# A change to a kernel

A Trainium2 kernel in raw Bass. Each change is traced through the code before it is run; then its result is given, and at the end why.

## The inputs

From the reference program:

~~~python
D_MODEL = 1024
BATCH = 1
SEQ = 256
DEPTH = 2
HEAD_DIM = 64
DIFF_HEADS = 4
DIFF_VDIM = 2 * HEAD_DIM
SB_HEADS = 8
DIFF_WIDTH = DIFF_HEADS * DIFF_VDIM
SB_WIDTH = SB_HEADS * HEAD_DIM
MIX_WIDTH = DIFF_WIDTH + SB_WIDTH
DIFF_QK = DIFF_HEADS * 2 * HEAD_DIM
SB_QK = SB_HEADS * HEAD_DIM
IN_WIDTH = 2 * DIFF_QK + DIFF_WIDTH + 2 * SB_QK + SB_WIDTH
Q_BLOCK = 128
PEER_HEADS = 8
N_KEYS = 128
N_EXPERTS = N_KEYS * N_KEYS
PEER_TOPK = 16
HALF_Q = 128
QUERY_DIM = 2 * HALF_Q
TOKEN_CHUNK = 128
DEEPNORM_ALPHA = (2.0 * DEPTH) ** 0.25
DEEPNORM_BETA = (8.0 * DEPTH) ** -0.25
LN_EPS = 1e-5
RMS_EPS = 1e-5
DH = 64
QBLK = 128
NSA_HEADS = 8
NSA_GROUPS = 2
NSA_R = NSA_HEADS // NSA_GROUPS
L_CMP = 32
D_CMP = 16
CMP_HIDDEN = 128
L_SLC = 64
N_SEL = 8
WINDOW = 512
MLA_HEADS = 4
MLA_NOPE = 64
MLA_ROPE = 32
MLA_V = 64
MLA_Q_LORA = 384
MLA_KV_LORA = 128
ROPE_THETA = 10000.0
FOX_HEADS = 4
XA_HEADS = 4
MEM_LEN = 256
D_FF = 4 * D_MODEL
T5_BUCKETS = 32
T5_MAX_DIST = 128
NEG = -1e30
def setup_inputs(seed=0):
    out = dict(first_inputs(seed))
    for name, value in second_inputs(seed + 1).items():
        if name != "x":
            out[name + "_2"] = value
    return out
def setup_inputs(seed=0):
    import zlib
    import numpy as np
    out = dict(_drawn_inputs(seed))
    spreads = {}
    factors = {'lam_q2': 3.022,
     'subln_g': 4.596,
     'cmp_pe_2': 7.113,
     'mla_q_norm_2': 8.0,
     'mla_kv_norm_2': 8.0}
    for name, (base, spread) in spreads.items():
        noise = np.random.default_rng([zlib.crc32(name.encode()), seed]).standard_normal(out[name].shape)
        drawn = base * np.exp(spread * noise) if base else spread * noise
        out[name] = __import__('jax').numpy.asarray(drawn.astype(out[name].dtype))
    for name, factor in factors.items():
        out[name] = (out[name] * factor).astype(out[name].dtype)
    return out
~~~

## The kernel

This version passes the check below. Parts that the changes do not touch are left out, as marked.

~~~python
import itertools
import math
from contextlib import ExitStack
import numpy as np
import concourse.bass as bass
from concourse import mybir
F32 = mybir.dt.float32
F32R = mybir.dt.float32r
U32 = mybir.dt.uint32
ALU = mybir.AluOpType
ACT = mybir.ActivationFunctionType
AX = mybir.AxisListType
P = 128
SEQ, D = 256, 1024
TT = SEQ // P
KC = D // P
LAYERS = 2
SLOTS = 4
TILE = 2048
NEG = -1e30
ALPHA = (2.0 * LAYERS) ** 0.25
HD = 64
# ... lines 23 to 32 left out
A_TILES = A_LN2 + 1
# ... lines 34 to 50 left out
B_TILES = B_LN3 + 1
assert A_TILES % SLOTS == 0 and B_TILES % SLOTS == 0
ALL_TILES = LAYERS * (A_TILES + B_TILES)
BLK = 16
GATES = SEQ * P // 2
BF16 = mybir.dt.bfloat16
ARENA = GATES + BLK * 512 + 2 * TILE + 2 * KC * SEQ + 2 * (P + 4 * P // 2) * 4
EARLY = 10
# ... lines 59 to 62 left out
CONST = {}
# ... lines 64 to 70 left out
N_CMP = 15
A_LAM, A_SUBG, A_LINI, A_LOUT, A_GB = 0, 256, 257, 258, 260
B_UQ, B_UKV, B_W2, B_PE, B_QN, B_KVN, B_BF, B_GB = 0, 1152, 1664, 1792, 1856, 1859, 1860, 1864
UNITS_A = 8
NSA_U, MLA_U, FOX_U, XA_U = 16, 4, 4, 4
UNITS_B = NSA_U + MLA_U + FOX_U + XA_U
def rings(base, turn):
    return 16 * (base + turn + 1)
class Steps:
    def __init__(self, eng, sem, start, per_layer, layer):
        self.eng, self.sem, self.n = eng, sem, 0
        self.start, self.per_layer, self.layer = start, per_layer, layer
    def after(self, ins):
        self.n += 1
        ins.then_inc(self.sem, 1)
        self.eng.wait_ge(self.sem, self.layer * self.per_layer + (self.start + self.n))
# ... lines 87 to 89 left out
def program(nc, stream, x_in, consts, table, scratch, out):
    ctx = ExitStack()
    with ctx:
        def sb(name, shape, dt=F32):
            return ctx.enter_context(nc.sbuf_tensor(name, shape, dt))
        def sem(name):
            return ctx.enter_context(nc.semaphore(name))
# ... lines 97 to 115 left out
        ps = [ctx.enter_context(nc.psum_tensor(f"ps{i}", [P, 512], F32)) for i in range(8)]
# ... lines 117 to 138 left out
        at = [0]
        def room(n, start=None):
            if start is not None:
                at[0] = start
            at[0] += n
            assert at[0] <= ARENA
            return arena[:, at[0] - n:at[0]]
# ... lines 146 to 151 left out
        slot_full = [sem(f"slot_full{s}") for s in range(SLOTS)]
        tile_done = sem("tile_done")
        small_read = sem("small_read")
        loaded = sem("loaded")
        ln_var, ln_std, ln_x = sem("ln_var"), sem("ln_std"), sem("ln_x")
        acc_first, ln_half = sem("acc_first"), sem("ln_half")
        xt_mm, xt_ready = sem("xt_mm"), sem("xt_ready")
        dve_step = sem("dve_step")
        stored = sem("stored")
        PA, PB = A_TILES // SLOTS, B_TILES // SLOTS
        def arrived(eng, block, l, k, i=0):
            base = l * PA if block == 1 else l * PB + LAYERS * PA
            eng.wait_ge(slot_full[k % SLOTS], (base + i + (k // SLOTS + 1)) * 16)
        def finished(eng, block, l, k, i=0):
            base = l * A_TILES if block == 1 else l * B_TILES + LAYERS * A_TILES
            eng.wait_ge(tile_done, base + 4 * i + (k + 2))
# ... lines 168 to 180 left out
        def up_tokens(w, src, bank, n=256):
# ... lines 182 to 194 left out
        def down_by_tokens(tiles, first, ready=None):
# ... lines 196 to 224 left out
        def norm_read(pe, n):
            pe.wait_ge(ln_x, n * TT + TT)
# ... lines 227 to 237 left out
        def act_turned(act, m, tt, first, last, which=None):
            for c in range(first, last):
                if c % 4 == 0:
                    act.wait_ge(xt_mm, m * 4 + (2 * tt + c // 4 + 1))
                to, src = xT[:, c, tt * P:(tt + 1) * P], ps[4 + 2 * tt + c // 4][:, c % 4 * P:(c % 4 + 1) * P]
# ... lines 243 to 269 left out
        def dve_norm(dve, step, n, block, l, k, added):
# ... lines 271 to 300 left out
            for tt in range(TT):
                dve.wait_ge(xt_mm, 4 * n + (4 + 2 * tt + 2))
                last = nc.vector.tensor_tensor(x[:, tt, :], x[:, tt, :], slot(k)[:, 0:D], ALU.mult)
# ... lines 304 to 310 stand in the diff
            def score(u):
# ... lines 312 to 324 stand in the diff
                    pe.wait_ge(pt_ev, base + u)
                for m in range(units[u]["turned"]):
                    for kt in range(units[u]["keys"] // P):
# ... lines 328 to 330 left out
            for u in range(2 if banks is None else len(units)):
# ... lines 332 to 334 left out
            for u in range(len(units)):
                turn(u)
                if u + 2 < len(units) and banks is None:
# ... lines 338 to 340 left out
                pe.wait_ge(pt_ev, base + (u + 1))
                for m in range(2):
                    last = values(units[u], m, PT[:, u % 2, m, :, :])
                last.then_inc(pv_mm, 1)
                if fill is not None:
                    fill(u, 1)
        def act_units(act, base, units, fill_out=None, after=None, banks=None):
            def exps(u):
                act.wait_ge(sm_max, base + (u + 1))
                if u >= 2:
                    act.wait_ge(pt_mm, base + (u - 1))
                klen = units[u]["keys"]
# ... lines 353 to 358 left out
            for u in range(len(units)):
# ... lines 360 to 363 left out
                act.wait_ge(pt_mm, base + (u + 1))
                if u >= 2:
                    act.wait_ge(pv_mm, base + (u - 1))
                n, maps = units[u]["keys"] // P, units[u]["turned"]
                nc.scalar.activation(PT[:, u % 2, 0:maps, 0:n, :],
                                     ps[6][:, :].rearrange("p (m k q) -> p m k q", m=2, k=2)[:, 0:maps, 0:n, :],
                                     ACT.Copy).then_inc(pt_ev, 1)
                if after is not None:
                    after(u)
        def dve_units(dve, step, base, units, scale_probs, after=None, banks=None):
            def bias(u):
                w = units[u]
                klen = w["keys"]
                dve.wait_ge(sc_mm, base + (u + 1))
                if u >= 2:
                    dve.wait_ge(sm_exp, base + (u - 1))
# ... lines 380 to 396 left out
            for u in range(len(units)):
                if u + 1 < len(units):
                    bias(u + 1)
                dve.wait_ge(sm_exp, base + (u + 1))
                step.after(nc.vector.reciprocal(rsum[:, u % 2, :], total[:, u % 2, :]))
                scale_probs(units[u], u, step).then_inc(sm_p, 1)
                if after is not None:
                    after(u)
        def plain_scale(unit, u, step):
            klen = unit["keys"]
            if unit["gate"] is not None:
                step.after(nc.vector.tensor_tensor(rsum[:, u % 2, :], rsum[:, u % 2, :], unit["gate"], ALU.mult))
            for m in range(2):
                e = E[:, u % 2, m, 0:klen]
# ... lines 411 to 413 left out
        qk = room(16 * SEQ, 0).rearrange("p (b n) -> p b n", b=16)
        vt = room(TT * 1024).rearrange("p (t n) -> p t n", t=TT)
        S = room(1024).rearrange("p (u m k) -> p u m k", u=2, m=2)
        E = room(1024).rearrange("p (u m k) -> p u m k", u=2, m=2)
        PT = room(1024).rearrange("p (u m k q) -> p u m k q", u=2, m=2, k=2)
        shared_top = at[0]
# ... lines 420 to 422 left out
        sb_z, sb_l = (room(8 * 384).rearrange("p (h n) -> p h n", h=8) for _ in range(2))
        sb_w = room(768).rearrange("p (u n) -> p u n", u=2)
        smA = room(512)
# ... lines 426 to 431 stand in the diff
        sc = room(TT * 16 * P).rearrange("p (t h n) -> p t h n", t=TT, h=16)
        sc2 = room(4 * P).rearrange("p (h n) -> p h n", h=4)
        top = room(TT * 256).rearrange("p (t h n) -> p t h n", t=TT, h=16)
# ... lines 435 to 450 left out
        keys = room(TILE, GATES + BLK * 512 + 2 * TILE + 2 * KC * SEQ)
        proj_ev = sem("proj_ev")
        lam_sum, lam_exp = sem("lam_sum"), sem("lam_exp")
        o_copied, ms_ready, ms_root, o_scaled, ot_mm, mix_ready = (
            sem(n) for n in ("o_copied", "ms_ready", "ms_root", "o_scaled", "ot_mm", "mix_ready"))
        z_mm, z_kept, z_abs, z_exp, z_log, z_fail = (
            sem(n) for n in ("z_mm", "z_kept", "z_abs", "z_exp", "z_log", "z_fail"))
        z_sum, z_exp_in, z_w, z_pv, z_out = (sem(n) for n in ("z_sum", "z_exp_in", "z_w", "z_pv", "z_out"))
        keys_ready, wq_ev, key_mm, key_ev = sem("keys_ready"), sem("wq_ev"), sem("key_mm"), sem("key_ev")
        g_diff, g_exp, chosen_ready, sel_mm, sel_ev = (
            sem(n) for n in ("g_diff", "g_exp", "chosen_ready", "sel_mm", "sel_ev"))
        hot_ready, hot_mm, gate_ev = sem("hot_ready"), sem("hot_mm"), sem("gate_ev")
        u_act, u_prod, wh_ready, u_w = sem("u_act"), sem("u_prod"), sem("wh_ready"), sem("u_w")
        hi_ready, lo_ready, xh_ready, xl_ready = sem("hi_ready"), sem("lo_ready"), sem("xh_ready"), sem("xl_ready")
        hot_rows = sem("hot_rows")
        eh_ready, el_ready = sem("eh_ready"), sem("el_ready")
# ... lines 467 to 469 left out
        early_h = [nc.alloc_sbuf_tensor_at(f"early_h{b}", [P, TILE], F32R,
                                           offset=arena_at + 4 * (GATES + BLK * 512 + (b - 1) * TILE)) for b in range(3)]
# ... lines 472 to 475 left out
        for qt in range(TT):
            for h in range(4):
                off = 0 if qt else P
# ... lines 479 to 488 stand in the diff
            n = w["keys"] // P
            for kt in range(n):
                diff_values.last = nc.tensor.matmul(ps[w["qt"]][:, w["h"] * P:(w["h"] + 1) * P], pt[:, kt, :],
# ... lines 492 to 494 left out
        def diff_scale(unit, u, step):
            klen = unit["keys"]
            e = E[:, u % 2, :, 0:klen]
# ... lines 498 to 587 left out
        def act_high_half(act, k, j, hf):
            n = slice(1024 * hf, 1024 * hf + 1024)
            nc.scalar.activation(tile_h[:, j % 2, n], slot(k + j)[:, n], ACT.Copy).then_inc(hi_ready, 1)
# ... lines 591 to 595 left out
        def act_high(act, block, l, k, i, j, free=False):
# ... lines 597 to 599 left out
            for hf in range(2):
                n = slice(1024 * hf, 1024 * hf + 1024)
                nc.scalar.activation(tile_h[:, j % 2, n], slot(k + j)[:, n], ACT.Copy).then_inc(hi_ready, 1)
# ... lines 603 to 619 left out
        def act_down_block(act, block, l, k, g, func, between=None, begun=False):
            def part(i, first):
                for j in range(4):
# ... lines 623 to 627 left out
                    nc.scalar.activation(w_hl[j % 2][:, 0, :], hbuf[:, bass.ds(4 * i + j, 1), :].rearrange("p o n -> p (o n)"),
                                         ACT.Copy).then_inc(wh_ready, 1)
# ... lines 630 to 665 left out
        def act_split_x(act):
            nc.scalar.activation(x_h[:, :, :], xT[:, :, :], ACT.Copy).then_inc(xh_ready, 1)
# ... lines 668 to 683 left out
        def act_early_high(act, l, n):
# ... lines 685 to 688 left out
            for hf in range(2):
                part = slice(1024 * hf, 1024 * hf + 1024)
                nc.scalar.activation(early_h[n % 3][:, part], slot(k)[:, part], ACT.Copy).then_inc(eh_ready, 1)
# ... lines 692 to 699 left out
        GROUPS = SEQ // 8
# ... lines 701 to 706 left out
        def pe_block1(pe, l):
# ... lines 708 to 714 left out
            for j in range(1, 6):
                if 2 <= j < 4:
                    pe.wait_ge(proj_ev, l * 12 + (j - 1))
                pe_project(pe, "features" if j < 4 else "tokens", A_PROJ, l * SPLIT_A - 1, j,
                           first_bank(j)).then_inc(tile_done, 1)
            pe.wait_ge(proj_ev, l * 12 + 4)
# ... lines 721 to 724 left out
            def proj_ahead():
                pe.wait_ge(proj_ev, l * 12 + 6)
                proj_run(0, FILL_LEAD)
            def proj_run(at, end):
                for n, m in (divmod(a, 16) for a in range(at, end)):
                    j, (c, fb) = 6 + n, divmod(m, 2)
                    if m == 0 and n >= 3:
                        pe.wait_ge(proj_ev, l * 12 + 6 + (n - 2))
# ... lines 733 to 735 left out
                    part_, out = slice(fb * P, (fb + 1) * P), ps[(7, 2, 3)[n % 3]][:, fb * SEQ:(fb + 1) * SEQ]
                    three = ((wh[:, c, part_], x_h[:, c, :]), (wh[:, c, part_], x_l[:, c, :]),
                             (wl[:, c, part_], x_h[:, c, :]))
                    for i, (lhs, rhs) in enumerate(three):
                        last = nc.tensor.matmul(out, lhs, rhs, start=(m == 0 and i == 0),
                                                stop=(c == KC - 1 and i == 2), skip_group_check=True)
                    if m == 15:
                        last.then_inc(tile_done, 1)
            pe_units(pe, l * UNITS_A, diff_units, diff_scores, diff_values, proj_piece, proj_ahead)
            pe.wait_ge(pt_ev, l * UNITS_A + UNITS_A)
            pe.wait_ge(proj_ev, l * 12 + 10)
            def sb_scores(h):
                part = slice(64 * (h % 2), 64 * (h % 2) + 64)
                q, kk = 8 + h // 2, 12 + h // 2
                bank = ps[4 + h % 4]
                if h >= 4:
                    pe.wait_ge(z_kept, l * 8 + (h - 3))
                nc.tensor.matmul(bank[:, 0:SEQ], qk[part, kk, 0:P], qk[part, q, :], start=True, stop=True)
                nc.tensor.matmul(bank[:, SEQ:SEQ + P], qk[part, kk, P:SEQ], qk[part, q, P:SEQ],
                                 start=True, stop=True).then_inc(z_mm, 1)
            def sb_sums(h):
# ... lines 757 to 759 left out
                f, bank = sb_l[:, h, :], ps[4 + h % 2]
                nc.tensor.matmul(bank[:, 0:SEQ], tri, f[:, 0:SEQ], start=True, stop=False)
                nc.tensor.matmul(bank[:, P:SEQ], ones, f[:, SEQ:SEQ + P], start=False, stop=True)
                nc.tensor.matmul(bank[:, SEQ:SEQ + P], tri, f[:, SEQ:SEQ + P], start=True,
                                 stop=True).then_inc(z_sum, 1)
            def sb_values(h):
                pe.wait_ge(z_w, l * 8 + (h + 1))
                bank = ps[6 + h // 2 % 2]
# ... lines 768 to 798 left out
            pe.wait_ge(proj_ev, l * 12 + 12)
# ... lines 800 to 865 left out
            def gate_rows(base, n, b):
                pe.wait_ge(hot_ready, base + n + (b + 1))
                pe.wait_ge(gate_ev, base + n + (b + 1))
# ... lines 869 to 873 left out
            base = l * (2 * GROUPS)
            for j in range(EARLY, BLK):
# ... lines 876 to 878 left out
                for m in range(16):
                    at = 16 * (j - EARLY) + m
# ... lines 881 to 890 left out
            with pe.Fori(0, BLK // 4) as i:
                for j in range(4):
                    pe_up(pe, k + 4 * BLK, s + 3 * BLK, g + 2 * BLK, i, j,
                          lambda b: gate_rows(base + GROUPS, 8 * i + 2 * j, b))
# ... lines 895 to 898 left out
        def act_block1(act, l):
# ... lines 900 to 902 left out
            act.wait_ge(lam_sum, l + 1)
            nc.scalar.activation(elam, lamp, ACT.Exp).then_inc(lam_exp, 1)
            def proj_out(j, bank):
# ... lines 906 to 912 stand in the diff
                else:
                    c = 512 * (j // 6) + (n - 4) * 256
                    nc.scalar.activation(vt[:, :, c:c + 256], src, ACT.Copy).then_inc(proj_ev, 1)
# ... lines 916 to 932 left out
            act.wait_ge(pv_mm, l * UNITS_A + UNITS_A)
            for tt in range(TT):
                nc.scalar.activation(O[:, tt, :], ps[tt][:, :], ACT.Copy).then_inc(o_copied, 1)
# ... lines 936 to 939 left out
            def sb_out(pair):
                act.wait_ge(z_pv, l * 8 + (2 * pair + 2))
                nc.scalar.activation(mixT[:, 4 + pair, :], ps[6 + pair % 2][:, 0:SEQ], ACT.Copy).then_inc(z_out, 1)
# ... lines 943 to 971 left out
            nc.scalar.activation(keys, slot(A_KEYS), ACT.Copy).then_inc(keys_ready, 1)
            act_norm(act, l * 2, 0)
            def queries_out(h):
                finished(act, 1, l, A_WQ + h)
                nc.scalar.activation(q2[:, 2 * h:2 * h + 2, :], ps[4 + h % 2][:, :].rearrange("p (a n) -> p a n", a=2),
                                     ACT.Copy).then_inc(wq_ev, 1)
            def scores_out(h):
                act.wait_ge(key_mm, l * 8 + (h + 1))
                nc.scalar.activation(sc[:, :, 2 * h:2 * h + 2, :],
                                     ps[6 + h % 2][:, :].rearrange("p (t s n) -> p t s n", t=TT, s=2),
                                     ACT.Copy).then_inc(key_ev, 1)
# ... lines 983 to 1000 left out
            for tt in range(TT):
                act.wait_ge(sel_mm, l * TT + (tt + 1))
                nc.scalar.activation(selT[:, 0:3, tt * P:(tt + 1) * P, :],
                                     ps[tt][:, 0:3 * P].rearrange("p (s t) -> p s t", s=3).unsqueeze(3)
                                     .to_broadcast([P, 3, P, 2]), ACT.Copy).then_inc(sel_ev, 1)
            act_apply(act, 1, l, A_EXP, (EARLY - 1) // 4, (EARLY - 1) % 4, ACT.Gelu)
            def gate_out(base, n, at, b):
                act.wait_ge(hot_mm, base + n + (b + 3))
                nc.scalar.activation(arena[:, bass.ds(at, 512)], ps[6 + b][:, :], ACT.Copy).then_inc(gate_ev, 1)
            base = l * (2 * GROUPS)
            for j in range(EARLY, BLK):
                first, end = groups_ahead(16 * (j - EARLY)), groups_ahead(16 * (j - EARLY) + 16)
# ... lines 1013 to 1032 left out
        def dve_block1(dve, l):
# ... lines 1034 to 1179 left out
            def one_hot(half, base, n, tok, b):
                dve.wait_ge(hot_mm, base + n + (b + 1))
# ... lines 1182 to 1191 left out
                dve.wait_ge(hot_rows, base + n + (b + 1))
# ... lines 1193 to 1208 left out
            base = l * (2 * GROUPS)
# ... lines 1210 to 1213 left out
            def gate(first):
                return lambda h, i, j: gates[:, :, bass.ds(8 * i + (first + 2 * j), 2)].rearrange("p t b -> p b t")
            dve_down_block(dve, k + BLK, s, g, gate(0), base + GROUPS)
            dve_up_block(dve, k + 2 * BLK, s + BLK)
            dve_down_block(dve, k + 3 * BLK, s + 2 * BLK, g + BLK, gate(2 * BLK))
            def second_half(i, j):
                for b in range(2):
                    if j == 0:
                        finished(dve, 1, l, k + 4 * BLK + b - 2)
                    one_hot(1, base + GROUPS, 8 * i + 2 * j, 64 * i + (16 * j + 8 * b), b)
            dve_up_block(dve, k + 4 * BLK, s + 3 * BLK, second_half)
            dve_down_block(dve, k + 5 * BLK, s + 4 * BLK, g + 2 * BLK, gate(0), base + 2 * GROUPS)
            dve_up_block(dve, k + 6 * BLK, s + 5 * BLK)
            dve_down_block(dve, k + 7 * BLK, s + 6 * BLK, g + 3 * BLK, gate(2 * BLK))
            dve_norm(dve, step, l * 2 + 1, 1, l, A_LN2, A_LN2 - 1)
            step.close()
# ... lines 1230 to 1239 stand in the diff
        misc = room(TT * 64).rearrange("p (t n) -> p t n", t=TT)
        assert at[0] <= shared_top - 3 * 1024
        at[0] = shared_top
        T = room(8 * 256).rearrange("p (h k) -> p h k", h=8)
        smB = room(TILE)
        sig_at = at[0]
        cT = room(4 * SEQ).rearrange("p (b n) -> p b n", b=4)
# ... lines 1247 to 1252 stand in the diff
        mkT = room(4 * SEQ).rearrange("p (h n) -> p h n", h=4)
        lfb = room(TT * 512).rearrange("p (t h n) -> p t h n", t=TT, h=4)
        hid = room(64).rearrange("p (s n) -> p s n", s=2)
        kcT = room(32)
        vc = room(2 * HD)
# ... lines 1258 to 1266 left out
        bd = room(384)
        assert at[0] <= GATES + BLK * 512
        oT = room(8 * SEQ, GATES + BLK * 512).rearrange("p (b n) -> p b n", b=8)
# ... lines 1270 to 1279 stand in the diff
            sem(n) for n in ("q_mm", "kv_mm", "kv_ev", "mla_ready", "mt_mm", "mt_ev"))
        xb_ready, hid_act, kc_mm, kc_ev = sem("xb_ready"), sem("hid_act"), sem("kc_mm"), sem("kc_ev")
        f_y, f_log, f_ready, f_mm, f_cum = (sem(n) for n in ("f_y", "f_log", "f_ready", "f_mm", "f_cum"))
        g_sig, cs_mm, cs_max, cs_exp, cs_p, ct_mm, ct_ev = (
            sem(n) for n in ("g_sig", "cs_mm", "cs_max", "cs_exp", "cs_p", "ct_mm", "ct_ev"))
        ob_ev, sig_ready, br_used, fill_ev = (sem(n) for n in ("ob_ev", "sig_ready", "br_used", "fill_ev"))
        x_ev, xo_ev = sem("x_ev"), sem("xo_ev")
        t_mm, t_ev, t_out, t_in, t_flip, t_ready = (
            sem(n) for n in ("t_mm", "t_ev", "t_out", "t_in", "t_flip", "t_ready"))
        causal = cs[:, CONST["causal"]]
        cum = cs[:, CONST["cum"]]
        rope = cs[:, CONST["rope"]].rearrange("p (t s n) -> p t s n", t=TT, s=2)
        cmpok = cs[:, CONST["cmpok"]].rearrange("p (t n) -> p t n", t=TT)
        CN = [7, 15]
# ... lines 1294 to 1297 left out
        def unit(kind, pair, qt, **more):
            n = P * (qt + 1)
            off = 0 if qt else P
            u = dict(kind=kind, pair=pair, qt=qt, keys=n, scale=1.0, minus=None, gate=None,
# ... lines 1302 to 1304 left out
        mix_units = []
        for pair in range(4):
            for qt in range(TT):
                for kind in (1, 2):
                    off = 0 if qt else P
                    mix_units.append(unit(kind, pair, qt, gate=gsig[:, qt, 2 * pair:2 * pair + 2, kind],
                                          table=[T[:, 2 * pair + m, off:256] for m in range(2)]))
        for pair in range(2):
            for qt in range(TT):
                mix_units.append(unit("mla", pair, qt, scale=96 ** -0.5))
        for pair in range(2):
            for qt in range(TT):
                mix_units.append(unit("fox", pair, qt, minus=[negcum[:, qt, 2 * pair + m:2 * pair + m + 1]
# ... lines 1318 to 1340 stand in the diff
            part = slice(64 * m, 64 * m + 64)
            col = qt * P
            h = 2 * pair + m
            if kind in (1, 2):
                bank, v = pair, (lambda kt: vsw[:, kt, (kind - 1) * P + (pair // 2) * HD:][:, 0:HD])
            elif kind == "mla":
                bank, col, v = pair, col + SEQ, (lambda kt: mv2[:, kt, h, :])
            elif kind == "fox":
                bank, col, v = 2 + pair, col + SEQ, (lambda kt: fv[:, kt, h * HD:(h + 1) * HD])
            else:
                bank, v = pair, (lambda kt: xv[:, kt, h * HD:(h + 1) * HD])
            out = ps[bank][part, col:col + P]
            n = w["keys"] // P
            for kt in range(n):
                last = nc.tensor.matmul(out, v(kt), pt[:, kt, :], start=(kt == 0 and kind != 2),
# ... lines 1356 to 1362 stand in the diff
            norm = 2 * LAYERS + 3 * l
            def small_and_norm_read():
                norm_read(pe, norm)
                pe.wait_ge(small_read, LAYERS + l + 1)
# ... lines 1367 to 1369 left out
            pe.wait_ge(xl_ready, 2 * LAYERS + 2 * l + 1)
            for j in range(1, 11):
                if j >= 4:
                    pe.wait_ge(b_ev, l * 12 + (j - 3))
                pe_project(pe, "features" if j < 7 else "tokens", B_PROJ, LAYERS * SPLIT_A + l * SPLIT_B - 1, j, 4 + j % 4).then_inc(tile_done, 1)
            arrived(pe, 2, l, B_PROJ + 11)
            pe.wait_ge(b_ev, l * 12 + 8)
            up_tokens(chunks(B_PROJ + 11), xT, 7, 64).then_inc(tile_done, 1)
            pe.wait_ge(b_ev, l * 12 + 12)
# ... lines 1379 to 1406 left out
            nc.tensor.matmul(ps[3][:, 4:8], cum[:, 0:P], lf[:, 1, :], start=False, stop=True).then_inc(f_mm, 1)
# ... lines 1408 to 1441 left out
            def gate_run(at, count):
                for n, m in (divmod(a, 16) for a in range(at, at + count)):
# ... lines 1444 to 1449 left out
                    part, out = slice(fb * P, (fb + 1) * P), ps[7][:, fb * SEQ:(fb + 1) * SEQ]
                    nc.tensor.matmul(out, wh[:, c, part], x_h[:, c, :], start=(m == 0), stop=False,
                                     skip_group_check=True)
                    nc.tensor.matmul(out, wh[:, c, part], x_l[:, c, :], start=False, stop=False, skip_group_check=True)
                    last = nc.tensor.matmul(out, wl[:, c, part], x_h[:, c, :], start=False, stop=(c == KC - 1),
                                            skip_group_check=True)
                    if m == 15:
                        last.then_inc(tile_done, 1)
            def gate_piece(u, part):
                if u < 20:
                    gate_run(16 + 8 * u + 4 * part, 4)
                else:
                    gate_run(176 + 3 * (u - 20) + part, 1 + part)
            pe_units(pe, done_b + l * UNITS_B, mix_units, b_scores, b_values, gate_piece, lambda: gate_run(0, 16))
            gate_run(188, 4)
            pe.wait_ge(ob_ev, l * 4 + 4)
            for i in range(4):
                k = B_BR + i
                arrived(pe, 2, l, k)
# ... lines 1469 to 1493 left out
            up_tokens(chunks(B_XV), chunks(B_MEM), 0).then_inc(tile_done, 2)
            pe.wait_ge(x_ev, l * 3 + 1)
            pe_turn_x(pe, norm, [1])
            arrived(pe, 2, l, B_XQ)
            up_as_turned(pe, norm + 1, chunks(B_XQ), 4, lambda: norm_read(pe, norm + 1)).then_inc(tile_done, 1)
            pe.wait_ge(x_ev, l * 3 + 3)
            pe_units(pe, done_b + l * UNITS_B + len(mix_units), mem_units, b_scores, b_values, banks=MEM_BANKS)
            pe.wait_ge(xo_ev, l * 2 + 2)
            arrived(pe, 2, l, B_XO)
            down_by_tokens([(slot(B_XO), lambda i, tt: xo[:, i, tt * P:(tt + 1) * P])], True)
            pe_turn_x(pe, norm + 1)
            g, s = LAYERS * PAIRS + l * MLP_PAIRS, LAYERS * SPLIT_A + l * SPLIT_B - 1 + PROJ_B + GATE_B
# ... lines 1506 to 1508 left out
            pe.wait_ge(xl_ready, 2 * LAYERS + 2 * l + 2)
# ... lines 1510 to 1516 left out
        done_b = LAYERS * UNITS_A
        def act_block2(act, l):
            dests = [nq[:, 0:2, :], nq[:, 2:4, :], kvc, ks, kw, fq, fk, vsw, fv, cqkv[:, :, 0:256], cqkv[:, :, 256:512],
                     misc]
            act.wait_ge(xt_ready, 6 * KC * l + (4 * LAYERS + 2) * KC)
# ... lines 1522 to 1524 left out
            for j in range(12):
                if j + 2 < 11:
                    act_high(act, 2, l, B_PROJ, 0, j + 2)
# ... lines 1528 to 1533 stand in the diff
            nc.scalar.activation(gsig.rearrange("p t h b -> p t (h b)"), misc[:, :, 32:56], ACT.Sigmoid)\
                .then_inc(g_sig, 1)
# ... lines 1536 to 1545 left out
            finished(act, 2, l, B_CMP + 1)
            for s in range(2):
                nc.scalar.activation(hid[:, s, 0:2 * N_CMP], ps[4][:, 2 * N_CMP * s:2 * N_CMP * (s + 1)],
                                     ACT.Gelu_apprx_tanh)\
                    .then_inc(hid_act, 1)
            act.wait_ge(kc_mm, l + 1)
            nc.scalar.activation(kcT[:, 0:2 * N_CMP], ps[6][:, 0:2 * N_CMP], ACT.Copy).then_inc(kc_ev, 1)
            nc.scalar.activation(vc[0:N_CMP, :], ps[7][0:N_CMP, 0:P], ACT.Copy).then_inc(kc_ev, 1)
            def gate_high(q):
                n, hf = divmod(q, 2)
                if hf == 0:
                    arrived(act, 2, l, B_GATE + n)
# ... lines 1558 to 1560 left out
            for tt in range(TT):
                act.wait_ge(kv_mm, l * 2 + (tt + 1))
                kv = ps[4 + tt][:, :].rearrange("p (h n) -> p h n", h=4)
                nc.scalar.activation(mk[:, tt, :, 0:HD], kv[:, :, 0:HD], ACT.Copy)
                nc.scalar.activation(mv2[:, tt, :, :], kv[:, :, HD:2 * HD], ACT.Copy).then_inc(kv_ev, 1)
            for tt in range(TT):
                act.wait_ge(cs_max, l * 2 + (tt + 1))
                s = cS[:, tt, :, 0:CN[tt]]
                nc.scalar.activation(s, s, ACT.Exp).then_inc(cs_exp, 1)
            for tt in range(TT):
                for j, dst in enumerate((mqT, mkT)):
# ... lines 1572 to 1575 left out
            for tt in range(TT):
                for g in range(2):
                    act.wait_ge(ct_mm, l * 4 + (2 * tt + g + 1))
                    nc.scalar.activation(PcT[0:CN[tt], tt, 4 * g:4 * g + 4, :],
                                         ps[4 + 2 * tt + g][0:CN[tt], :].rearrange("p (h q) -> p h q", h=4),
                                         ACT.Copy).then_inc(ct_ev, 1)
            def gate_out(n):
                finished(act, 2, l, B_GATE + n)
                nc.scalar.activation(sig[:, n // 3, n % 3, :], ps[7][:, :], ACT.Copy).then_inc(fill_ev, 1)
            def heads_out(b):
                act.wait_ge(pv_mm, done_b + l * UNITS_B + (20, 20, 22, 24)[b])
                nc.scalar.activation(oT[:, 2 * b:2 * b + 2, :], ps[b][:, :].rearrange("p (a n) -> p a n", a=2),
                                     ACT.Copy).then_inc(ob_ev, 1)
# ... lines 1589 to 1600 left out
            act_units(act, done_b + l * UNITS_B, mix_units, between_units, high_after)
            heads_out(3)
            gate_out(11)
            act.wait_ge(fill_ev, l * 12 + 12)
            for i in range(4):
                nc.scalar.activation(sig[:, i, :, :], sig[:, i, :, :], ACT.Sigmoid).then_inc(sig_ready, 1)
# ... lines 1607 to 1614 stand in the diff
                                 scale=HD ** -0.5).then_inc(x_ev, 1)
            act_units(act, done_b + l * UNITS_B + len(mix_units), mem_units, banks=MEM_BANKS)
            act.wait_ge(pv_mm, done_b + (l + 1) * UNITS_B)
            for b in range(2):
                nc.scalar.activation(xo[:, b, :], ps[b][:, 0:SEQ], ACT.Copy).then_inc(xo_ev, 1)
# ... lines 1620 to 1623 left out
            act_down_block(act, 2, l, B_MLP + BLK, LAYERS * PAIRS + l * MLP_PAIRS, ACT.Relu)
            act_norm(act, norm + 2, 2)
        def dve_block2(dve, l):
            step = Steps(dve, dve_step, LAYERS * DVE_A, DVE_B, l)
            dve_split_x(dve, 2 * LAYERS + 2 * l)
            for j in range(1, 3):
                dve_low(dve, B_PROJ, LAYERS * SPLIT_A + l * SPLIT_B - 1, 0, j)
            dve.wait_ge(small_read, LAYERS + l + 1)
# ... lines 1632 to 1634 left out
            dve.wait_ge(b_ev, l * 12 + 3)
            for g in range(2):
                for part in range(2):
                    for s in range(2):
                        rows = slice(HD * s, HD * s + HD)
                        src = kvc[rows, g, 16 * part:16 * part + 16 * N_CMP].rearrange("p (n l) -> p l n", l=16)
# ... lines 1641 to 1647 left out
            dve.wait_ge(b_ev, l * 12 + 12)
# ... lines 1649 to 1698 left out
            for tt in range(TT):
                n = CN[tt]
                first = 31 if tt else 159
# ... lines 1702 to 1762 left out
        def _(sp):
# ... lines 1764 to 1773 left out
            for tt in range(TT):
                sp.wait_ge(ln_x, all_norms * TT + (tt + 1))
# ... lines 1776 to 1778 left out
        def _(pool):
            pool.wait_ge(t_ev, 1)
            pool.dma_start(scratch[:, :], bd[0:8, :]).then_inc(t_out, 16)
# ... lines 1782 to 1787 stand in the diff
            for l in range(LAYERS):
                arrived(pool, 2, l, B_SMALL)
                pool.wait_ge(xt_ready, 6 * KC * l + (4 * LAYERS + 2) * KC)
# ... lines 1791 to 1796 stand in the diff
            act.sem_inc(gate_ev, 2)
            act.wait_ge(t_mm, 1)
            nc.scalar.activation(bd[0:8, :], ps[0][0:8, 0:384], ACT.Copy).then_inc(t_ev, 1)
            for tt in range(TT):
                act_turned(act, 0, tt, 0, KC)
            for l in range(LAYERS):
                act_block1(act, l)
            for l in range(LAYERS):
                act_block2(act, l)
        @block.vector
        def _(dve):
            dve.wait_ge(loaded, 48)
            dve.sem_inc(ln_x, TT)
            nc.vector.tensor_copy(iota_b[:, :], iota)
            dve.wait_ge(t_out, 16)
            for l in range(LAYERS):
# ... lines 1813 to 1889 left out
def lay_out(v):
    s = np.zeros((ALL_TILES, P, TILE), np.float32)
    for l in range(LAYERS):
# ... lines 1893 to 1923 left out
        at = np.cumsum((0,) + sizes)
        nq, kc, vc, ks, vs, kw, vw, ng, cq, ckv, kr, fq, fk, fv, ff = (w[:, a:a + n] for a, n in zip(at, sizes))
# ... lines 1926 to 1962 left out
~~~

## The check

Each version is built for the chip and then run in the instruction-level simulator with its race detector on. The run must end, and the outputs must be finite and agree with the reference within bounds. A version can fail by a data race, a semaphore race, a deadlock, NaN or inf, wrong values, a read of memory that it has not written, or a refusal by the build. The simulator fills memory that was never written with NaN and refuses most reads of bytes that still belong to an earlier tile.

## Change 1, to the kernel above

~~~diff
--- before.py
+++ after.py
@@ -304,7 +304,7 @@
             step.after(last)
             for tt in range(TT):
                 nc.vector.tensor_tensor(x[:, tt, :], x[:, tt, :], slot(k)[:, D:2 * D], ALU.add).then_inc(ln_x, 1)
-        sc_first = sem("sc_first")
+        pad_ready = sem("pad_ready")
         sc_mm, sm_max, sm_exp, sm_p = sem("sc_mm"), sem("sm_max"), sem("sm_exp"), sem("sm_p")
         pt_mm, pt_ev, pv_mm = sem("pt_mm"), sem("pt_ev"), sem("pv_mm")
         def pe_units(pe, base, units, scores, values, fill=None, lead=None, banks=None):
@@ -312,13 +312,8 @@
                 if u >= 2 and banks is None:
                     pe.wait_ge(sm_max, base + (u - 1))
                 bank = ps[4 + u % 2 if banks is None else banks[u]]
-                for m in range(2):
-                    klen = units[u]["keys"]
-                    last = scores(units[u], m, bank[:, m * 256:m * 256 + klen])
-                    if m == 0:
-                        last.then_inc(sc_first, 1)
-                        pe.wait_ge(sc_first, base + (u + 1))
-                last.then_inc(sc_mm, 1)
+                out = bank[:, :].rearrange("p (m k) -> p m k", m=2)[:, :, 0:units[u]["keys"]]
+                scores(units[u], out).then_inc(sc_mm, 1)
             def turn(u):
                 pe.wait_ge(sm_p, base + (u + 1))
                 if u >= 1:
@@ -426,6 +421,16 @@
         lam2, lamp, ms, rs = room(128), room(2), room(8), room(8)
         neglam = room(1)
         elam = room(2)
+        kpad = room(4 * 2 * SEQ).rearrange("p (h m n) -> p h m n", h=4, m=2)
+        assert at[0] <= GATES + BLK * 512
+        def rows_of(m):
+            return slice(HD * m, HD * m + HD)
+        def clear(t):
+            return nc.gpsimd.memset(t.rearrange("p h m n -> p (h m n)"), 0.0)
+        def keys_out(t, first, src):
+            for m in range(2):
+                last = nc.scalar.activation(t[rows_of(m), first:first + 2, m, :], src[rows_of(m), :, :], ACT.Copy)
+            return last
         WIDE, NARROW = 4, 4
         PAIRED = WIDE * 16 + (16 - WIDE) * NARROW
         q2 = room(16 * SEQ, 0).rearrange("p (b n) -> p b n", b=16)
@@ -479,10 +484,9 @@
                 t = alibi[:, h, off:256]
                 diff_units.append(dict(keys=P * (qt + 1), qt=qt, h=h, table=[t, t], scale=1.0, minus=None, gate=None,
                                        turned=1))
-        def diff_scores(w, m, out):
-            part = slice(64 * m, 64 * m + 64)
-            return nc.tensor.matmul(out, qk[part, w["h"], w["qt"] * P:(w["qt"] + 1) * P],
-                                    qk[part, 4 + w["h"], 0:w["keys"]], start=True, stop=True)
+        def diff_scores(w, out):
+            return nc.tensor.matmul(out, qk[:, w["h"], w["qt"] * P:(w["qt"] + 1) * P],
+                                    kpad[:, w["h"], :, 0:w["keys"]], start=True, stop=True)
         def diff_values(w, m, pt):
             if m:
                 return diff_values.last
@@ -906,7 +910,10 @@
                 finished(act, 1, l, A_PROJ + j)
                 src = ps[bank][:, :].rearrange("p (a n) -> p a n", a=2)
                 n = j % 6
-                if n < 4:
+                if 2 <= j < 4:
+                    act.wait_ge(pad_ready, l + 1)
+                    keys_out(kpad, 2 * (j - 2), src).then_inc(proj_ev, 1)
+                elif n < 4:
                     to = 8 * (j // 6) + 2 * n
                     scale = HD ** -0.5 if n < 2 else 1.0
                     nc.scalar.activation(qk[:, to:to + 2, :], src, ACT.Copy, scale=scale).then_inc(proj_ev, 1)
@@ -1230,10 +1237,8 @@
         at[0] = 0
         nq = room(4 * SEQ).rearrange("p (b n) -> p b n", b=4)
         kvc = room(2 * SEQ).rearrange("p (b n) -> p b n", b=2)
-        ks = room(2 * SEQ).rearrange("p (b n) -> p b n", b=2)
-        kw = room(2 * SEQ).rearrange("p (b n) -> p b n", b=2)
+        kw = room(4 * SEQ).rearrange("p (b m n) -> p b m n", b=2, m=2)
         fq = room(2 * SEQ).rearrange("p (b n) -> p b n", b=2)
-        fk = room(2 * SEQ).rearrange("p (b n) -> p b n", b=2)
         vsw = room(TT * 256).rearrange("p (t n) -> p t n", t=TT)
         fv = room(TT * 256).rearrange("p (t n) -> p t n", t=TT)
         cqkv = room(TT * 512).rearrange("p (t n) -> p t n", t=TT)
@@ -1247,6 +1252,7 @@
         mq = room(TT * 384).rearrange("p (t h n) -> p t h n", t=TT, h=4)
         mk = room(TT * 384).rearrange("p (t h n) -> p t h n", t=TT, h=4)
         xb = room(32 * 64).rearrange("p (l s g n) -> p l s g n", l=32, s=2, g=2)
+        ks = room(4 * SEQ).rearrange("p (b m n) -> p b m n", b=2, m=2)
         sig = room(12 * 512, sig_at).rearrange("p (i b n) -> p i b n", i=4, b=3)
         mv2 = room(TT * 256).rearrange("p (t h n) -> p t h n", t=TT, h=4)
         mqT = room(4 * SEQ).rearrange("p (h n) -> p h n", h=4)
@@ -1270,10 +1276,13 @@
         sq = room(TT * 512).rearrange("p (t n) -> p t n", t=TT)
         merged = room(8 * SEQ, GATES + BLK * 512 + 2 * TILE).rearrange("p (b n) -> p b n", b=8)
         xq = room(2 * SEQ).rearrange("p (b n) -> p b n", b=2)
-        xk = room(2 * SEQ).rearrange("p (b n) -> p b n", b=2)
         xv = room(TT * 256).rearrange("p (t n) -> p t n", t=TT)
         xo = room(2 * SEQ).rearrange("p (b n) -> p b n", b=2)
-        PcT = room(TT * 1024).rearrange("p (t h q) -> p t h q", t=TT, h=8)
+        xo_end = at[0]
+        PcT = room(TT * 1024, GATES + BLK * 512 + 2 * TILE + 2 * KC * SEQ).rearrange("p (t h q) -> p t h q", t=TT, h=8)
+        assert xo_end <= GATES + BLK * 512 + 2 * TILE + 2 * KC * SEQ
+        fk = room(4 * SEQ).rearrange("p (b m n) -> p b m n", b=2, m=2)
+        xk = room(4 * SEQ, GATES + BLK * 512 + 2 * TILE + 2 * KC * SEQ).rearrange("p (b m n) -> p b m n", b=2, m=2)
         b_ev, b_rms, b_root, b_scaled, c_mm, c_ev = (
             sem(n) for n in ("b_ev", "b_rms", "b_root", "b_scaled", "c_mm", "c_ev"))
         q_mm, kv_mm, kv_ev, mla_ready, mt_mm, mt_ev = (
@@ -1318,23 +1327,29 @@
                                                               for m in range(2)]))
         MEM_BANKS = [4, 5, 2, 3]
         mem_units = [unit("mem", pair, qt, keys=SEQ, table=None) for pair in range(2) for qt in range(TT)]
-        def b_scores(w, m, out):
+        def b_scores(w, out):
             kind, pair, qt = w["kind"], w["pair"], w["qt"]
             q = slice(qt * P, (qt + 1) * P)
-            part = slice(64 * m, 64 * m + 64)
             if kind in (1, 2):
                 k = ks if kind == 1 else kw
-                return nc.tensor.matmul(out, nq[part, pair, q], k[part, pair // 2, 0:w["keys"]], start=True, stop=True)
+                return nc.tensor.matmul(out, nq[:, pair, q], k[:, pair // 2, :, 0:w["keys"]], start=True, stop=True)
             if kind == "mla":
+                for m in range(2):
+                    h = 2 * pair + m
+                    last = nc.tensor.matmul(out[:, m, :], mqT[0:96, h, q], mkT[0:96, h, 0:w["keys"]], start=True,
+                                            stop=True)
+                return last
+            if kind == "mem":
+                return nc.tensor.matmul(out, xq[:, pair, q], xk[:, pair, :, :], start=True, stop=True)
+            nc.tensor.matmul(out, fq[:, pair, q], fk[:, pair, :, 0:w["keys"]], start=True, stop=False,
+                             skip_group_check=True)
+            for m in range(2):
                 h = 2 * pair + m
-                return nc.tensor.matmul(out, mqT[0:96, h, q], mkT[0:96, h, 0:w["keys"]], start=True, stop=True)
-            if kind == "mem":
-                return nc.tensor.matmul(out, xq[part, pair, q], xk[part, pair, :], start=True, stop=True)
-            h = 2 * pair + m
-            nc.tensor.matmul(out, fq[part, pair, q], fk[part, pair, 0:w["keys"]], start=True, stop=False)
-            last = nc.tensor.matmul(out, lfb[:, 0, h, :], cum[:, 0:w["keys"]], start=False, stop=(qt == 0))
-            if qt:
-                last = nc.tensor.matmul(out[:, P:SEQ], lfb[:, 1, h, :], cum[:, 0:P], start=False, stop=True)
+                last = nc.tensor.matmul(out[:, m, :], lfb[:, 0, h, :], cum[:, 0:w["keys"]], start=False,
+                                        stop=(qt == 0), skip_group_check=True)
+                if qt:
+                    last = nc.tensor.matmul(out[:, m, P:SEQ], lfb[:, 1, h, :], cum[:, 0:P], start=False, stop=True,
+                                            skip_group_check=True)
             return last
         def b_values(w, m, pt):
             kind, pair, qt = w["kind"], w["pair"], w["qt"]
@@ -1356,7 +1371,7 @@
                                         stop=(kt == n - 1 and kind != 1), skip_group_check=(kind in (1, 2)))
             if kind == 2:
                 g = pair // 2
-                last = nc.tensor.matmul(out, vc[0:CN[qt], g * HD:(g + 1) * HD], PcT[0:CN[qt], qt, h, :],
+                last = nc.tensor.matmul(out, vc[:, g * HD:(g + 1) * HD], PcT[:, qt, h, :],
                                         start=False, stop=True, skip_group_check=True)
             return last
         def pe_block2(pe, l):
@@ -1528,6 +1543,10 @@
                 finished(act, 2, l, B_PROJ + j)
                 n = 64 if j == 11 else 256
                 src = ps[4 + j % 4][:, :].rearrange("p (a n) -> p a n", a=2)[:, :, 0:n]
+                if j in (3, 4, 6):
+                    act.wait_ge(pad_ready, LAYERS + 2 * l + 1)
+                    keys_out(dests[j], 0, src).then_inc(b_ev, 1)
+                    continue
                 nc.scalar.activation(dests[j], src, ACT.Copy, scale=HD ** -0.5 if j in (0, 1, 5) else 1.0)\
                     .then_inc(b_ev, 1)
             act.wait_ge(b_ev, l * 12 + 12)
@@ -1607,8 +1626,11 @@
             norm = 2 * LAYERS + 3 * l
             def memory_out(i):
                 finished(act, 2, l, (B_XK, B_XV)[i])
-                nc.scalar.activation((xk, xv)[i], ps[(7, 0)[i]][:, :].rearrange("p (a n) -> p a n", a=2),
-                                     ACT.Copy).then_inc(x_ev, 1)
+                src = ps[(7, 0)[i]][:, :].rearrange("p (a n) -> p a n", a=2)
+                if i == 0:
+                    act.wait_ge(pad_ready, LAYERS + 2 * l + 2)
+                out = keys_out(xk, 0, src) if i == 0 else nc.scalar.activation(xv, src, ACT.Copy)
+                out.then_inc(x_ev, 1)
             act_norm(act, norm, 0, memory_out)
             finished(act, 2, l, B_XQ)
             nc.scalar.activation(xq, ps[4][:, :].rearrange("p (a n) -> p a n", a=2), ACT.Copy,
@@ -1782,6 +1804,8 @@
             pool.wait_ge(t_out, 16)
             band = bass.AP(tensor=scratch.tensor, offset=0, ap=[[1, P], [384, 8], [1, 256]])
             for l in range(LAYERS):
+                pool.wait_ge(ln_x, 2 * l * TT + TT)
+                clear(kpad).then_inc(pad_ready, 1)
                 pool_early_lows(pool, l)
             pool.wait_ge(tile_done, (LAYERS - 1) * A_TILES + (A_EXP + 7 * BLK + 1))
             pool.dma_start(band_in.rearrange("p (h k) -> p h k", h=8), band).then_inc(t_in, 16)
@@ -1791,6 +1815,12 @@
                 nc.gpsimd.tensor_copy(gb[:, :, :, :].rearrange("p n s c -> p (n s c)"),
                                       slot(B_SMALL)[:, B_GB:B_GB + 6 * KC])
                 nc.gpsimd.tensor_copy(smB, slot(B_SMALL)).then_inc(small_read, 1)
+                for t in (ks, kw, fk):
+                    clear(t)
+                nc.gpsimd.memset(vc, 0.0)
+                nc.gpsimd.memset(PcT.rearrange("p t h q -> p (t h q)"), 0.0).then_inc(pad_ready, 1)
+                pool.wait_ge(pv_mm, done_b + l * UNITS_B + len(mix_units))
+                clear(xk).then_inc(pad_ready, 1)
         @block.scalar
         def _(act):
             act.sem_inc(u_act, 2)
~~~

### Trace

1. The hunks, in order.
 - `sc_first` is replaced by `pad_ready`.
 - `score` makes one call over a `[P, 2, keys]` view of the bank. The increment and wait between the maps go.
 - `kpad` (2048 words), an assert, `rows_of`, `clear` and `keys_out` are new.
 - `diff_scores` contracts over 128 rows against `kpad`.
 - `proj_out` sends j = 2, 3 to `kpad`.
 - Block 2: `kw`, `ks`, `fk`, `xk` double to 1024 words. `ks` moves behind `xb`, `fk` behind `PcT`, and `xk` onto `PcT`. `xv` and `xo` shift.
 - `b_scores` is widened; `vc`/`PcT` are used on all rows.
 - Scalar copies wait on `pad_ready`. Pool clears the pads.

2. Arithmetic of the padding. `keys_out` writes `t[rows_of(m), first:first + 2, m, :]`: map 0 holds rows 0-63, map 1 rows 64-127, and the other halves are zero. A 128-row contraction of `qk[:, h, q]` with `kpad[:, h, m, :]` gives exactly the 64-row product per map. For j=2 `first` is 0, for j=3 it is 2, so heads 0-3 are filled. j=8 gives n=2 but fails `2 <= j < 4`, so it still reaches `qk` block 12. `sb_scores` reads blocks 8-11 and 12-15; printed readers no longer touch 4-7. The moving operand has at most 2*256 = 512 columns, one bank, which is legal by the Trainium skill's TensorE page.

3. The removed `sc_first` wait. Does any pair still need it? It separated matmuls on rows 0-63 and 64-127 into one bank; different row tiles may not write one bank together, by the skill's PSUM page. Diff, NSA and mem units now issue one full-height matmul. Fox uses full-height operands throughout. MLA issues two on rows 0:96, the same row start, so no second row tile exists. The bank-reuse wait `sm_max, base + (u - 1)` and the `sc_mm` increment (one per unit) remain. No pair is left that the wait was protecting.

4. Accumulation bits. Fox, qt=1: the first matmul has start=True over both maps, 512 columns. Then come map 0's `lfb` matmul, its `P:SEQ` part, then map 1's, all start=False: they add, with no further start in the bank. At qt=0 the view covers columns 0-127 and 256-383, and the adds hit those only. MLA's second start clears map 0's bits, but nothing adds to map 0 afterwards and data stays. These sums come out as before.

5. `pad_ready` counts. Block 1 increments once per layer: 1, 2, against waits l+1 = 1, 2. Block 2, l=0: `PcT` gives 3 against LAYERS+1 = 3, `xk` gives 4 against 4; l=1: 5 and 6 against 5 and 6. Only Pool increments. `ks`, `kw`, `fk`, `vc` have no increment of their own: could a core be unfinished? The skill's GPSIMD page makes completion wait for all eight cores, and each core takes instructions in turn over its own partitions, so `PcT`'s completion covers them.

6. `kpad` clear. Pool waits `ln_x, 2*l*TT + TT`: 2 at l=0 (the vector engine's `sem_inc(ln_x, TT)`), 6 at l=1, that is after layer 0's second norm. Could `bd` overlap at the start? Scalar writes it before `t_ev`, and Pool waits `t_out` 16 before clearing. At l=1, gates and `hbuf` uses of layer 0 feed that norm. Scalar waits `pad_ready` before copying, PE waits `proj_ev` l*12+4 before the units. Pool's early lows for layer 1 now wait too, but they belong to tiles behind layer 1's projections, so no cycle appears.

7. Space. Block 1 from printed lines: 4096+2048+3072 = 9216, +6144+768+512 = 16640, +149 = 16789, +2048 = 18837, against 24576. Lines 420-422 are left out, so the total cannot be formed. At the top, `PcT` 2048 + `fk` 1024 = 3072 words from GATES+BLK*512+2*TILE+2*KC*SEQ. ARENA's last term is 2*(128+256)*4 = 3072, so at[0] equals ARENA and `<=` holds. `merged`+`xq`+`xv`+`xo` = 2048+3*512 = 3584 ≤ 4096. The low block shrinks by 512 words.

8. `ks` against `sig`. From `sig_at`: `cT` 1024, `mq` 768, `mk` 768, `xb` 2048, so `ks` is 4608-5631. `sig` covers 0-6143 and slice n starts at 512n, so n=9 and n=10 land on `ks`. Does `gate_out(9)` come too soon? Gate 9 is pieces 144-159, run at `16 + 8 * u`, so u=16 and 17. The last kind 1 unit is pair 3, qt 1: u = 14, its score issued earlier still. `finished` waits for gate 9's last matmul, and matmuls complete in program order, so the overwrite follows every read.

9. Clears in block 2. Pool first waits `xt_ready` 6*KC*l + 10*KC: 80 at l=0, 128 at l=1, the turned x of the previous block's or layer's last norm. Uses of `hbuf`, `sig`, `fk`, `xk` in the layer before feed that norm. Scalar reaches j=3 only with `pad_ready` 3 (or 5), and PE units follow `b_ev` 12. The added `continue` skips only the ordinary copy, and each j still increments `b_ev` once. `band_in`'s address is left out.

10. `xk` over `PcT`. Pool waits `pv_mm` done_b + 28l + 24, i.e. every mix unit's values are done; `PcT` is read only there. `xk` covers `PcT`'s first 1024 words and misses `fk`. Scalar waits before copying, PE waits `x_ev` l*3+3. The clear's producer does not need `x_ev`, so no loop. At l=1 `PcT` is cleared again.

11. Full-height `vc`/`PcT`. Scalar fills `vc` rows 0-14 and `PcT` rows 0-6 or 0-14, after its j=3 wait; rows beyond are zero from the memsets. At qt=0, `vc` rows 7-14 meet zero `PcT` rows, and `vc` is finite. No unwritten byte is read.

12. Operands: memsets by Pool touch SBUF only, and the copies out of PSUM are on the scalar engine, so both are legal. The shifted `xv`/`xo` stay within the same 4096-word region, whose `x_h`/`x_l` reads by `gate_run` precede `up_tokens` for `B_XV`.

13. No fault stands. The riskiest access is `sig` slices 9 and 10 over `ks`, closed by `finished(act, 2, l, B_GATE + n)` after u=17. The residual doubt is in unprinted layout lines. The forecast is a pass.

Verdict before the run: it passes the check (chance of passing: 85 in 100).

### Result

The version passed the check. It also gave the right result on a Trainium2 chip.

## Why change 1 passed

A near version failed with a data race:

~~~text
RaceCondition: Serialization hazard (Pool instruction with Q7 core 4 writing SBUF partitions 64-79 then Pool instruction with Q7 core 0 writing SBUF partitions 64-79): the earlier instruction is Pool instruction #65 and engine Pool is only synchronized with Pool instructions through #62 when the current instruction issues; two Q7 cores both reading, or both writing, the same 16 SBUF partitions at the same time can corrupt data and hang the Pool engine (seen on trn2 hardware). Make the Pool engine wait for the earlier instruction's completion before it issues the current one.
Earlier instruction:
[cut]
~~~

From that version to this one (the hunks that bear on the fault; 4 others are left out):

~~~diff
--- before.py
+++ after.py
@@ -426,7 +426,6 @@
         def rows_of(m):
             return slice(HD * m, HD * m + HD)
-        def clear_pads(t):
-            nc.gpsimd.memset(t[rows_of(1), :, 0, :], 0.0)
-            return nc.gpsimd.memset(t[rows_of(0), :, 1, :], 0.0)
+        def clear(t):
+            return nc.gpsimd.memset(t.rearrange("p h m n -> p (h m n)"), 0.0)
         def keys_out(t, first, src):
             for m in range(2):
@@ -914,4 +912,5 @@
                 n = j % 6
                 if 2 <= j < 4:
+                    act.wait_ge(pad_ready, l + 1)
                     keys_out(kpad, 2 * (j - 2), src).then_inc(proj_ev, 1)
                 elif n < 4:
@@ -1548,4 +1545,5 @@
                 src = ps[4 + j % 4][:, :].rearrange("p (a n) -> p a n", a=2)[:, :, 0:n]
                 if j in (3, 4, 6):
+                    act.wait_ge(pad_ready, LAYERS + 2 * l + 1)
                     keys_out(dests[j], 0, src).then_inc(b_ev, 1)
                     continue
@@ -1631,4 +1628,6 @@
                 finished(act, 2, l, (B_XK, B_XV)[i])
                 src = ps[(7, 0)[i]][:, :].rearrange("p (a n) -> p a n", a=2)
+                if i == 0:
+                    act.wait_ge(pad_ready, LAYERS + 2 * l + 2)
                 out = keys_out(xk, 0, src) if i == 0 else nc.scalar.activation(xv, src, ACT.Copy)
                 out.then_inc(x_ev, 1)
@@ -1807,5 +1806,5 @@
             for l in range(LAYERS):
                 pool.wait_ge(ln_x, 2 * l * TT + TT)
-                clear_pads(kpad).then_inc(pad_ready, 1)
+                clear(kpad).then_inc(pad_ready, 1)
                 pool_early_lows(pool, l)
             pool.wait_ge(tile_done, (LAYERS - 1) * A_TILES + (A_EXP + 7 * BLK + 1))
@@ -1818,9 +1817,9 @@
                 nc.gpsimd.tensor_copy(smB, slot(B_SMALL)).then_inc(small_read, 1)
                 for t in (ks, kw, fk):
-                    clear_pads(t)
+                    clear(t)
                 nc.gpsimd.memset(vc, 0.0)
                 nc.gpsimd.memset(PcT.rearrange("p t h q -> p (t h q)"), 0.0).then_inc(pad_ready, 1)
                 pool.wait_ge(pv_mm, done_b + l * UNITS_B + len(mix_units))
-                clear_pads(xk).then_inc(pad_ready, 1)
+                clear(xk).then_inc(pad_ready, 1)
         @block.scalar
         def _(act):
~~~

The change adds a run of Pool memsets with no wait between them: `clear` on `ks`, `kw` and `fk`, then `vc` and `PcT`. They directly follow two full-height `tensor_copy` calls. The message shows the deciding rule: Q7 cores are counted from the operand's start partition, and two cores must not both write the same 16 partitions unless Pool waits between them. The GPSIMD page also says that consecutive Pool instructions are no barrier between cores.

The line that keeps this right is `nc.gpsimd.memset(t.rearrange("p h m n -> p (h m n)"), 0.0)`. Every printed Pool compute operand then starts at partition 0, so core 4 alone serves partitions 64-79.

The near version's `memset(t[rows_of(1), :, 0, :], 0.0)` started at 64, so core 0 served 64-79. An earlier full-height instruction had put core 4 there, as the message reports for Pool #65. The message does not name the lines. The pair is likely the `smB` copy and the first memset of `clear_pads(ks)`, since no wait stands between them.

A full clear also zeroes the half that holds keys, so `keys_out` must come after it. `act.wait_ge(pad_ready, ...)` before each `keys_out` gives that order; the diff shows these three waits as added, and the near version's printed lines have none before `keys_out`.

The trace in hindsight. The forecast was right. Step 5 came closest to deciding it: "each core takes instructions in turn over its own partitions" holds only because every printed memset starts at partition 0, which the trace never checked. It therefore named `sig` over `ks` as the riskiest access and missed the Pool core hazard. Its counts hold: `pad_ready` 1 to 6, `xt_ready` 80 and 128, the printed part of block 1 at 18837 of 24576 words, `ks` at 4608-5631 under `sig` slices 9 and 10.

Step 6 on the layer 1 early lows, step 7's total, step 9's `band_in` and step 12's place for `x_h` and `x_l` lean on left-out lines. The pass settles these doubts for the simulator's check.

To carry over. When a change adds Pool memsets on a partition slice beside full-height Pool instructions, compare their start partitions: a different start gives the same 16 partitions to another Q7 core, and Pool then needs a wait or an explicit drain between them. If the clear is widened to full height instead, check that every write of live data waits for it.
